# Token mixer with gated recurrence, compressed-key attention and forgetting attention, with residual

A Trainium2 kernel in raw Bass, and a series of changes to it. Each change is traced through the code, then its result is given.

The kernel projects a 512-token input chunk by chunk on the tensor engine, with operands split into high and low parts, and feeds the results to a linear recurrence, a three-branch attention and a forgetting attention before the output projection. Outside the compressed-key branch, attention runs in units of one entry of `heads` and one 128-token tile, 64 units in a first pass and 32 in a second. In each step the tensor engine makes scores for unit `s`, transposes probabilities of unit `s - 3` and multiplies values of unit `s - 5`, while the vector engine takes row maxima and the scalar engine takes exponentials. Scores use four PSUM banks, transposed probabilities two (`PT`) and head outputs two (`OUT`), with SBUF rings `probs` of four slots and `pT` of three. Counting semaphores such as `p_ready`, `pT_ready`, `av_done` and `head_done` order the engines, and `link` makes an engine wait for its own last instruction.

## The inputs

The reference program's inputs, by name, type and shape:

~~~text
x: float32 [1, 512, 1024]
norm_g: float32 [1, 1024]
w_in: float32 [1, 1024, 4896]
w_out: float32 [1, 1536, 1024]
conv_w: float32 [1, 4, 512]
conv_b: float32 [1, 512]
lru_wa: float32 [1, 8, 64, 64]
lru_ba: float32 [1, 512]
lru_wx: float32 [1, 8, 64, 64]
lru_bx: float32 [1, 512]
lru_lambda: float32 [1, 512]
nsa_q_g: float32 [1, 64]
nsa_k_g: float32 [1, 3, 64]
cmp_pe_k: float32 [1, 32, 64]
cmp_pe_v: float32 [1, 32, 64]
cmp_wk: float32 [1, 32, 64, 64]
cmp_wv: float32 [1, 32, 64, 64]
nsa_gate_b: float32 [1, 24]
fox_q_g: float32 [1, 64]
fox_k_g: float32 [1, 64]
fox_f_b: float32 [1, 8]
~~~

## The kernel

This version passes the check below. Parts that the changes do not touch are left out, as marked.

~~~python
from contextlib import ExitStack
import numpy as np
import concourse.bass as bass
from concourse import mybir
F32 = mybir.dt.float32
F32R = mybir.dt.float32r
BF16 = mybir.dt.bfloat16
ACT = mybir.ActivationFunctionType
ALU = mybir.AluOpType
AX = mybir.AxisListType
P = 128
SEQ, D = 512, 1024
HD = 64
KT = D // P
NT = SEQ // P
LRU_T = 512 // P
HEADS = 8
KVH = 2
GROUP = HEADS // KVH
CMP_LEN, CMP_STRIDE = 32, 16
N_CMP = (SEQ - CMP_LEN) // CMP_STRIDE + 1
CMP_PAD = 32
CONV = 4
D_MIX = 1536
ET = D_MIX // P
EPS = 1e-6
NEG = -1e30
CHUNKS = ([("u", j) for j in range(4)] + [("fg", 0), ("kc", 0), ("vc", 0), ("ks", 0), ("kw", 0)]
# ... lines 29 to 31 left out
N_IN = len(CHUNKS)
N_STREAM = N_IN + ET
AT = {x: c for c, x in enumerate(CHUNKS)}
NORMED = [c for c, (kind, _) in enumerate(CHUNKS) if kind in ("ks", "kw", "nq", "fq", "fk")]
TOKEN_MAJOR = ("vn", "vf")
NSA_END = AT["zl", 3] + 1
FOX_END = AT["zn", 3] + 1
RAW, HL = 2, 4
AHEAD = 3
T_LAG, V_LAG = 3, 5
S_RING, P_RING, PT_RING, M_RING = 4, 4, 3, 8
COLS = {"u": 0, "zl": 512, "nq": 1024, "kc": 1536, "vc": 1664, "ks": 1792, "vs": 1920, "kw": 2048, "vw": 2176,
        "gl": 2304, "zn": 2328, "fq": 2840, "fk": 3352, "vf": 3864, "fl": 4376, "zf": 4384}
CH = {}
# ... lines 46 to 51 left out
CH_W = _at
IDENT, BLOCK, CAUSAL, CMPMASK, CONST_W = 0, P, 2 * P, 3 * P, 3 * P + NT * CMP_PAD
FIRST_Z = AT["zn", 0]
TAIL_AT = (AT["ks", 0], AT["kw", 0], AT["vn", 0], AT["vn", 1])
GAIN = {"ks": "ks_g", "kw": "kw_g", "nq": "nq_g", "fq": "fq_g", "fk": "fk_g"}
def program(nc, xT, x_tok, w_in, w_out, chan, const, lru_w, cmp_w, out):
    ctx = ExitStack()
    with ctx:
        def sem(name):
            return ctx.enter_context(nc.semaphore(name))
        def sb(name, shape, dt=F32, where=ctx):
            return where.enter_context(nc.sbuf_tensor(name, shape, dt))
# ... lines 64 to 67 left out
        chn = sb("chn", [P, CH_W])
        ident, block_mean = (cst[:, o:o + P] for o in (IDENT, BLOCK))
        ones = sb("ones", [P, P])
        ident_b = sb("ident_b", [P, P], BF16)
# ... lines 72 to 103 left out
        with ExitStack() as v:
            xh = sb("xh", [P, KT, SEQ], F32R, v)
            xl = sb("xl", [P, KT, SEQ], F32R, v)
            with ExitStack() as m:
# ... lines 108 to 115 left out
                    x_raw = sb("x_raw", [P, KT, SEQ], F32, w)
                with ExitStack() as w:
                    u_pad = sb("u_pad", [P, LRU_T, SEQ + CONV - 1], F32, w)
                    xc = sb("xc", [P, LRU_T, SEQ], F32, w)
                    tau = sb("tau", [P, LRU_T, SEQ], F32, w)
                    ig = sb("ig", [P, LRU_T, SEQ], F32, w)
                    lru_w_sb = sb("lru_w_sb", [P, 2, LRU_T, P], F32, w)
                with ExitStack() as w:
                    v_fox = sb("v_fox", [P, NT, HEADS * HD], F32, w)
                    o_fox = sb("o_fox", [P, NT, HEADS * HD], F32, w)
                    head_out = sb("head_out", [P, NT * HD], F32, w)
                    probs = sb("probs", [P, P_RING, SEQ], F32, w)
                    pT = sb("pT", [P, PT_RING, SEQ], F32, w)
            with ExitStack() as m:
                q_fox = sb("q_fox", [P, HEADS, SEQ], F32R, m)
                kh_fox = sb("kh_fox", [P, HEADS, SEQ], F32R, m)
                kl_fox = sb("kl_fox", [P, HEADS, SEQ], F32R, m)
            with ExitStack() as m:
                yh = sb("yh", [P, ET, SEQ], F32R, m)
                yl = sb("yl", [P, ET, SEQ], F32R, m)
        with ExitStack() as v:
            x_res = sb("x_res", [P, NT, D], F32, v)
            y_out = sb("y_out", [P, NT, D], F32, v)
        bank = [ctx.enter_context(nc.psum_tensor(f"bank{i}", [P, SEQ], F32)) for i in range(8)]
        PROJ = (bank[0], bank[1])
        AUX_A, AUX_B, MEAN = bank[2], bank[3], bank[4]
        NORM_W = bank[5]
        SCORE = (bank[4], bank[5], bank[6], bank[0])
        PT = (bank[7], bank[1])
        PTB = len(PT)
        OUT = (bank[2], bank[3])
        x_loaded = [sem(f"x_loaded{k}") for k in range(KT)]
        const_loaded, chan_loaded = sem("const_loaded"), sem("chan_loaded")
        lru_w_loaded, cmp_w_loaded = sem("lru_w_loaded"), sem("cmp_w_loaded")
        raw_loaded = [sem(f"raw_loaded{i}") for i in range(RAW)]
        wh_ready, wl_ready, w_used = sem("wh_ready"), sem("wl_ready"), sem("w_used")
        xh_ready, xl_ready, x_sq = sem("xh_ready"), sem("xl_ready"), sem("x_sq")
        x_sq_used = sem("x_sq_used")
        std_ready = sem("std_ready")
        rstd_ready, rstd_T, rcol_ready = sem("rstd_ready"), sem("rstd_T"), sem("rcol_ready")
        small_consts = sem("small_consts")
        proj_done, proj_read = sem("proj_done"), sem("proj_read")
        conv_first, conv_done = sem("conv_first"), sem("conv_done")
        lru_gates, lru_sig, lru_tau = sem("lru_gates"), sem("lru_sig"), sem("lru_tau")
        lam_act, csp_ready = sem("lam_act"), sem("csp_ready")
        zl_sig, zl_done, sel_ready = sem("zl_sig"), sem("zl_done"), sem("sel_ready")
        ones_ready = sem("ones_ready")
        lru_sqrt, lru_seed = sem("lru_sqrt"), sem("lru_seed")
        lru_ix, lru_ixs, lru_h = sem("lru_ix"), sem("lru_ixs"), sem("lru_h")
        fg_act, gates_T, gates_ready, c_ready = sem("fg_act"), sem("gates_T"), sem("gates_ready"), sem("c_ready")
        kv_shifted = [sem("kv_shifted_k"), sem("kv_shifted_v")]
        kv_pe_ready, cmp_prod = sem("kv_pe_ready"), sem("cmp_prod")
        cmp_evac, cmp_sq, cmp_mean, cmp_std = sem("cmp_evac"), sem("cmp_sq"), sem("cmp_mean"), sem("cmp_std")
        k_cmp_n, k_cmp_hr, k_cmp_ready = sem("k_cmp_n"), sem("k_cmp_hr"), sem("k_cmp_ready")
        v_cmp_T, v_cmp_ready = sem("v_cmp_T"), sem("v_cmp_ready")
        sq_ready, norm_mean, norm_seed = sem("sq_ready"), sem("norm_mean"), sem("norm_seed")
        normed, h_ready, l_ready, stacked = sem("normed"), sem("h_ready"), sem("l_ready"), sem("stacked")
        cmp_s, cmp_shift, cmp_exp, cmp_p = sem("cmp_s"), sem("cmp_shift"), sem("cmp_exp"), sem("cmp_p")
        cmp_pT, cmp_pT_sb, cmp_o, cmp_o_read = sem("cmp_pT"), sem("cmp_pT_sb"), sem("cmp_o"), sem("cmp_o_read")
        s_ready, max_ready, p_ready = sem("s_ready"), sem("max_ready"), sem("p_ready")
        pT_ready, pT_dve, pT_act = sem("pT_ready"), sem("pT_dve"), sem("pT_act")
        av_done, head_done = sem("av_done"), sem("head_done")
        oT_ready, z_sig, y_ready = sem("oT_ready"), sem("z_sig"), sem("y_ready")
        yh_ready, yl_ready = sem("yh_ready"), sem("yl_ready")
        out_sum, out_ready, res_loaded, stored = sem("out_sum"), sem("out_ready"), sem("res_loaded"), sem("stored")
        def chain(eng, name):
            s, n = sem(name), [0]
            def link(ins):
                n[0] += 1
                ins.then_inc(s, 1)
                eng().wait_ge(s, n[0])
            return link
        def proj_units(c):
            return sum(1 if k not in TOKEN_MAJOR else NT if j % 2 == 0 else 0 for k, j in CHUNKS[:c])
        def nth_normed(c):
            return NORMED.index(c)
        def stack_copies(c):
            return sum(4 if CHUNKS[x][0] in ("nq", "fq") else 8 for x in NORMED[:c])
        def wait_slot(eng, c):
            k = c - HL
            if k >= N_IN:
                eng.wait_ge(w_used, k - N_IN + 1)
            elif k >= 0:
                eng.wait_ge(proj_done, proj_units(k + 1))
        heads = [("nsa", h, b) for h in range(HEADS) for b in (1, 2)] + [("fox", h, 0) for h in range(HEADS)]
        NSA_UNITS, UNITS = 2 * HEADS * NT, len(heads) * NT
        def scores_of(u):
            group, h, b = heads[u // NT]
            if group == "nsa":
                k = 2 * (b - 1) + h // GROUP
                return q_nsa[:, h, :], kh_nsa[:, k, :], kl_nsa[:, k, :]
            return q_fox[:, h, :], kh_fox[:, h, :], kl_fox[:, h, :]
        def values_of(u):
            group, h, b = heads[u // NT]
            if group == "nsa":
                k = 2 * (b - 1) + h // GROUP
                return v_nsa[:, :, k * HD:(k + 1) * HD]
            return v_fox[:, :, h * HD:(h + 1) * HD]
        def by_token(ap):
            return ap.rearrange("p (t q) -> p t q", t=NT)
        def wait_pT(eng, u):
            if u % NT == NT - 1:
                eng.wait_ge(pT_act, u // NT + 1)
            else:
                eng.wait_ge(pT_dve, 3 * (u // NT) + u % NT + 1)
        def steps(first, last):
            return [(s, (lambda u: u if first <= u < last else None)) for s in range(first, last + V_LAG + 2)]
        block = ctx.enter_context(nc.Block())
        @block.sync
        def _(sp):
            def load_w(c):
                if c >= N_STREAM:
                    return
                if c >= RAW:
                    sp.wait_ge(wl_ready, c - RAW + 1)
                src = w_in[c] if c < N_IN else w_out[c - N_IN]
                sp.dma_start(raw[:, c % RAW, :], src).then_inc(raw_loaded[c % RAW], 16)
# ... lines 233 to 253 left out
            def pair_up(i):
                sp.wait_ge(proj_read, proj_units(AT["kc" if i == 0 else "vc", 0]) + 1)
                if i == 1:
                    sp.wait_ge(kv_pe_ready, 1)
                for g in range(KVH):
                    half = slice(g * HD, (g + 1) * HD)
                    sp.dma_start(kv_pair[0:HD, g, :], kv_cm[half, i, :]).then_inc(kv_shifted[i], 16)
                    sp.dma_start(kv_pair[HD:P, g, 0:SEQ - 1], kv_cm[half, i, 1:SEQ]).then_inc(kv_shifted[i], 16)
# ... lines 262 to 313 left out
        def _(act):
            link = chain(lambda: act, "act_chain")
            def split(c):
                if c >= N_STREAM:
                    return
                act.wait_ge(raw_loaded[c % RAW], 16 * (c // RAW + 1))
                wait_slot(act, c)
                act.activation(wh[:, c % HL, :], raw[:, c % RAW, :], ACT.Copy).then_inc(wh_ready, 1)
            def ch(name, j=0):
                return chn[:, CH[name] + j:CH[name] + j + 1]
            def rsqrt_seed(x, scale, y, y2, w, rows=P):
                big = scale != 1.0
                link(act.activation(y, x, ACT.Ln, bias=(eps64 if big else eps1)[0:rows, :], scale=scale))
                link(act.activation(y, y, ACT.Exp, scale=-0.5))
                act.activation(y2, y, ACT.Square)
                return act.activation(w, x, ACT.Identity, bias=half_eps[0:rows, int(big):int(big) + 1],
                                      scale=-0.5 * scale)
# ... lines 331 to 347 left out
            def after(c):
# ... lines 349 to 363 left out
                if c in NORMED:
# ... lines 365 to 367 left out
                    if n == 0:
                        act.wait_ge(c_ready, 1)
                    if n >= 1:
                        act.wait_ge(normed, n)
                    rsqrt_seed(MEAN[:, :], 64.0 if eighth else 1.0, std[:, :], work[:, :],
                               NORM_W[:, :]).then_inc(norm_seed, 1)
                    act.wait_ge(normed, n + 1)
                    if n >= 1:
                        act.wait_ge(stacked, 16 * stack_copies(n))
                    act.activation(h_stage[:, :], qr[:, n % 2, :], ACT.Copy).then_inc(h_ready, 1)
            def z_gate(c):
                i = c - FIRST_Z
                act.wait_ge(proj_read, proj_units(c) + 1)
                if i >= 1:
                    act.wait_ge(y_ready, i)
                act.activation(sq[:, :], qr[:, i % 2, :], ACT.Sigmoid).then_inc(z_sig, 1)
            def unit_exp(u):
                v, t = divmod(u, NT)
                act.wait_ge(max_ready, u + 1)
                if u >= P_RING:
                    act.wait_ge(pT_ready, u - P_RING + 1)
                if v >= 3:
                    act.wait_ge(head_done, v - 2)
                n = (t + 1) * P
                act.activation(probs[:, u % P_RING, 0:n], SCORE[u % S_RING][:, 0:n], ACT.Exp,
                               bias=negmax[:, u % M_RING:u % M_RING + 1],
                               accum_out=rsum[:, v % 3, t:t + 1]).then_inc(p_ready, 1)
            def attention(first, last):
                for s, inside in steps(first, last):
                    u = inside(s - T_LAG)
                    if u is not None and u % NT == NT - 1:
                        act.wait_ge(pT_ready, u + 1)
                        if u >= PT_RING:
                            act.wait_ge(av_done, u - PT_RING + 1)
                        act.activation(pT[:, u % PT_RING, :], PT[u % PTB][:, :], ACT.Copy).then_inc(pT_act, 1)
                    if inside(s) is not None:
                        unit_exp(s)
            act.wait_ge(chan_loaded, 16)
            for k in range(KT):
                act.wait_ge(x_loaded[k], 16)
                act.activation(xh[:, k, :], x_raw[:, k, :], ACT.Copy, scale=ch("norm_g", k)).then_inc(xh_ready, 1)
            for c in range(AHEAD):
                split(c)
            act.wait_ge(small_consts, 1)
            act.wait_ge(x_sq_used, KT)
            act.activation(rstd_bc[:, :], MEAN[:, :], ACT.Sqrt, bias=eps1[:, :], scale=1.0 / D).then_inc(std_ready, 1)
            lam = chn[:, CH["lam"]:CH["lam"] + LRU_T]
            act.preload_act_table_set("natural_log_exp_and_others")
            link(act.activation(csp[:, 1, :], lam, ACT.Abs))
            link(act.activation(csp[:, 1, :], csp[:, 1, :], ACT.Exp, scale=-1.0))
            act.activation(csp[:, 1, :], csp[:, 1, :], ACT.Ln, bias=one1[:, :]).then_inc(lam_act, 1)
            for c in range(NSA_END):
                split(c + AHEAD)
                before(c)
                if c >= 1:
                    after(c - 1)
                if c == AT["kc", 0]:
                    act.wait_ge(lru_tau, LRU_T)
                    act.wait_ge(conv_done, LRU_T)
                    for j in range(LRU_T):
                        act.activation(u_pad[:, j, 0:SEQ], tau[:, j, :], ACT.Sqrt, scale=4.0).then_inc(lru_sqrt, 1)
                    act.preload_act_table_set("natural_log_exp_and_others")
                    for j in range(LRU_T):
                        act.wait_ge(lru_ix, j + 1)
                        link(act.activation(xc[:, j, :], tau[:, j, :], ACT.Ln, bias=one1[:, :]))
                        act.activation(xc[:, j, :], xc[:, j, :], ACT.Exp, scale=-1.0).then_inc(lru_seed, 1)
# ... lines 434 to 442 left out
                if c == AT["vn", 0]:
                    act.wait_ge(k_cmp_n, 1)
                    for half in (slice(0, HD), slice(HD, P)):
                        act.activation(k_cmp_h[half, :, :], k_cmp[:, :, :], ACT.Copy).then_inc(k_cmp_hr, 1)
                if CHUNKS[c][0] == "zl":
                    t = CHUNKS[c][1]
# ... lines 449 to 462 left out
            for e in range(LRU_T):
                act.activation(yh[:, e, :], y_lru[:, e, :], ACT.Copy).then_inc(yh_ready, 1)
            for e in range(4):
                act.activation(by_token(yh[:, LRU_T + e, :]), o_nsa[:, :, e * P:(e + 1) * P],
                               ACT.Copy).then_inc(yh_ready, 1)
            for c in range(FOX_END, N_IN):
                split(c + AHEAD)
                z_gate(c)
                i = c - FIRST_Z
                act.wait_ge(y_ready, i + 1)
                act.activation(yh[:, LRU_T + i, :], qr[:, i % 2, :], ACT.Copy).then_inc(yh_ready, 1)
            for e in range(ET):
                split(N_IN + e + AHEAD)
        @block.vector
        def _(dve):
            link = chain(lambda: dve, "dve_chain")
            def ch(name, j=0):
                return chn[:, CH[name] + j:CH[name] + j + 1]
            def evac(c):
                kind, j = CHUNKS[c]
                if kind in TOKEN_MAJOR:
                    if j % 2:
                        return
                    for t in range(NT):
# ... lines 487 to 490 left out
                        else:
                            dst = v_fox[:, t, j * P:(j + 2) * P]
                        dve.tensor_scalar(dst, PROJ[unit % 2][:, 0:2 * P], rstd_col[:, t:t + 1], None,
                                          ALU.mult).then_inc(proj_read, 1)
                    return
# ... lines 496 to 506 left out
                elif kind in ("zn", "zf"):
                    i = c - FIRST_Z
                    dst = qr[:, i % 2, :]
                    if i == 0:
                        dve.wait_ge(l_ready, len(NORMED))
                    elif kind == "zn" and i >= 2:
                        dve.wait_ge(y_ready, i - 1)
# ... lines 514 to 570 left out
            def branch_gates():
                dve.wait_ge(gates_T, 1)
                dve.tensor_copy(gates[:, :, :], AUX_A[:, 0:NT * 64].rearrange("p (t c) -> p t c", t=NT)
                                [:, :, 32:32 + 3 * HEADS]).then_inc(gates_ready, 1)
            def lru_tail(j):
                t, h, g, d = tau[:, j, :], u_pad[:, j, 0:SEQ], ig[:, j, :], xc[:, j, :]
                dve.wait_ge(lru_seed, j + 1)
                dve.wait_ge(lru_ixs, j + 1)
                link(dve.scalar_tensor_tensor(h, t, 1.0, d, ALU.add, ALU.mult))
                link(dve.scalar_tensor_tensor(d, h, 2.0, d, ALU.subtract, ALU.mult))
                link(dve.scalar_tensor_tensor(t, t, 1.0, d, ALU.subtract, ALU.mult))
                link(dve.scalar_tensor_tensor(g, g, -1.0, d, ALU.mult, ALU.mult))
                dve.tensor_tensor_scan(h, t, g, 0.0, ALU.mult, ALU.add).then_inc(lru_h, 1)
            def pair_pe(i):
                dve.wait_ge(kv_shifted[i], 64)
                if i == 1:
                    dve.wait_ge(cmp_prod, 1)
                pairs = kv_pair[:, :, :].rearrange("p g (n j two) -> p g n j two", j=8, two=2)
                for part in range(2):
                    o = CH["pe_k" if i == 0 else "pe_v"] + 8 * part
                    for g in range(KVH):
                        pe_row = chn[:, o:o + 8].unsqueeze(1).broadcast_to([P, SEQ // 16, 8])
                        ins = dve.tensor_tensor(kv_pe[:, part, g, :, :], pairs[:, g, :, :, 0], pe_row, ALU.add)
                ins.then_inc(kv_pe_ready, 1)
            def cmp_out(i):
                dve.wait_ge(cmp_prod, i + 1)
                dve.wait_ge(small_consts, 1)
                src = (AUX_A if i == 0 else AUX_B)[0:HD, 0:KVH * CMP_PAD].rearrange("p (g n) -> p g n", g=KVH)
                dve.tensor_copy((k_cmp if i == 0 else v_cmp)[:, :, 0:N_CMP], src[:, :, 0:N_CMP]).then_inc(cmp_evac, 1)
            def cmp_norm():
                dve.wait_ge(cmp_std, 1)
                kc, ks, ky, kw = (x[:, :, :].rearrange("p g n -> p (g n)") for x in (k_cmp, k_cmp_sq, k_cmp_y, k_cmp_w))
                link(dve.tensor_tensor(ks, ks, kw, ALU.mult))
                link(dve.scalar_tensor_tensor(ky, ks, 1.5, ky, ALU.add, ALU.mult))
                dve.scalar_tensor_tensor(kc, kc, ch("kcmp_g")[0:HD], ky, ALU.mult, ALU.mult).then_inc(k_cmp_n, 1)
                dve.wait_ge(k_cmp_hr, 2)
                for half in (slice(0, HD), slice(HD, P)):
                    dve.tensor_tensor(k_cmp_l[half, :, :], k_cmp[:, :, :], k_cmp_h[0:HD, :, :].bitcast(F32),
                                      ALU.subtract).then_inc(k_cmp_ready, 1)
            def cmp_values():
                dve.wait_ge(v_cmp_T, 1)
                for g in range(KVH):
                    for r in range(GROUP):
                        dve.tensor_copy(v_blocks[32 * r:32 * r + 32, g, r * HD:(r + 1) * HD],
                                        AUX_B[0:CMP_PAD, g * HD:(g + 1) * HD]).then_inc(v_cmp_ready, 1)
            def cmp_probs(t):
# ... lines 617 to 626 left out
                link(dve.tensor_reduce(mx, p3, AX.X, ALU.max))
                link(dve.tensor_scalar(mx, mx, NEG / 10, None, ALU.max))
                dve.tensor_tensor(p3, p3, mx.unsqueeze(2).broadcast_to([P, HEADS, CMP_PAD]),
                                  ALU.subtract).then_inc(cmp_shift, 1)
# ... lines 631 to 633 left out
                link(dve.tensor_reduce(sm, p3, AX.X, ALU.add))
                link(dve.tensor_scalar(sm, sm, 1e-30, None, ALU.max))
                link(dve.reciprocal(rc, sm))
                link(dve.tensor_tensor(rc, rc, gates[:, t, 0:3 * HEADS:3], ALU.mult))
                dve.tensor_tensor(p3, p3, rc.unsqueeze(2).broadcast_to([P, HEADS, CMP_PAD]),
                                  ALU.mult).then_inc(cmp_p, 1)
            def cmp_transposed(t):
                dve.wait_ge(cmp_pT, t + 1)
                if t == 0:
                    dve.wait_ge(normed, 6)
                if t >= 1:
                    dve.wait_ge(cmp_o, t)
                dve.tensor_copy(std[:, 0:2 * P], PT[0][:, 0:2 * P]).then_inc(cmp_pT_sb, 1)
            def cmp_out_read(t):
                dve.wait_ge(cmp_o, t + 1)
                dve.tensor_copy(o_nsa[:, t, :], OUT[t % 2][:, :]).then_inc(cmp_o_read, 1)
            def z_times_o(c):
                i = c - FIRST_Z
                z = qr[:, i % 2, :]
                dve.wait_ge(oT_ready, i + 1)
                dve.wait_ge(z_sig, i + 1)
                link(dve.tensor_tensor(z, z, sq[:, :], ALU.mult))
                o = by_token(OUT[i % 2][:, :])
                if i < 4:
                    dst = o_nsa[:, :, i * P:(i + 1) * P]
                else:
                    dst = by_token(z)
                dve.tensor_tensor(dst, by_token(z), o, ALU.mult).then_inc(y_ready, 1)
            def finish_head(v):
                group, h, b = heads[v]
                dve.wait_ge(av_done, NT * (v + 1))
                if v >= 1:
                    dve.wait_ge(head_done, v)
                link(dve.reciprocal(rcp[:, 0, :], rsum[:, v % 3, :]))
                o = OUT[v % 2][:, 0:NT * HD].rearrange("p (t d) -> p t d", t=NT)
                if group == "nsa":
                    if v == 0:
                        dve.wait_ge(cmp_o_read, NT)
                    link(dve.tensor_tensor(rcp[:, 0, :], rcp[:, 0, :], gates[:, :, 3 * h + b], ALU.mult))
                    scaled = head_out[:, :].rearrange("p (t d) -> p t d", t=NT)
                    link(dve.tensor_tensor(scaled, o, rcp[:, 0, :].unsqueeze(2).broadcast_to([P, NT, HD]), ALU.mult))
                    acc = o_nsa[:, :, h * HD:(h + 1) * HD]
                    dve.tensor_tensor(acc, acc, scaled, ALU.add).then_inc(head_done, 1)
                else:
                    dve.tensor_tensor(o_fox[:, :, h * HD:(h + 1) * HD], o,
                                      rcp[:, 0, :].unsqueeze(2).broadcast_to([P, NT, HD]),
                                      ALU.mult).then_inc(head_done, 1)
            def attention(first, last):
                for s, inside in steps(first, last):
                    if inside(s) is not None:
                        n = (s % NT + 1) * P
                        dve.wait_ge(s_ready, s + 1)
                        if s >= M_RING:
                            dve.wait_ge(p_ready, s - M_RING + 1)
                        dve.tensor_reduce(negmax[:, s % M_RING:s % M_RING + 1], SCORE[s % S_RING][:, 0:n], AX.X,
                                          ALU.max, negate=True).then_inc(max_ready, 1)
                    u = inside(s - T_LAG)
                    if u is not None and u % NT < NT - 1:
                        n = (u % NT + 1) * P
                        dve.wait_ge(pT_ready, u + 1)
                        if u >= PT_RING:
                            dve.wait_ge(av_done, u - PT_RING + 1)
                        dve.tensor_copy(pT[:, u % PT_RING, 0:n], PT[u % PTB][:, 0:n]).then_inc(pT_dve, 1)
                    u = inside(s - V_LAG - 1)
                    if u is not None and u % NT == NT - 1:
                        finish_head(u // NT)
            dve.wait_ge(chan_loaded, 16)
            for k in range(KT):
                dve.wait_ge(x_loaded[k], 16)
                if k >= 2:
                    dve.wait_ge(x_sq_used, k - 1)
                dve.tensor_tensor(qr[:, k % 2, :], x_raw[:, k, :], x_raw[:, k, :], ALU.mult).then_inc(x_sq, 1)
                dve.wait_ge(xh_ready, k + 1)
                dve.scalar_tensor_tensor(xl[:, k, :], x_raw[:, k, :], ch("norm_g", k), xh[:, k, :].bitcast(F32),
                                         ALU.mult, ALU.subtract).then_inc(xl_ready, 1)
            dve.wait_ge(const_loaded, 16)
            dve.tensor_copy(ident_b[:, :], ident)
            dve.tensor_copy(mask_b[:, :], cst[:, CAUSAL:CAUSAL + P])
            sel = work[0:96, 0:HEADS]
            link(dve.tensor_tensor(sel, cst[0:96, IDENT:IDENT + HEADS], cst[0:96, IDENT + 32:IDENT + 32 + HEADS],
                                   ALU.add))
            link(dve.tensor_tensor(sel, sel, cst[0:96, IDENT + 64:IDENT + 64 + HEADS], ALU.add))
            dve.tensor_copy(head_sel[:, :, :], sel.unsqueeze(2).broadcast_to([96, HEADS, P])).then_inc(sel_ready, 1)
            dve.wait_ge(lam_act, 1)
            lam = chn[:, CH["lam"]:CH["lam"] + LRU_T]
            link(dve.tensor_scalar(csp[:, 0, :], lam, -1.0, 0.0, ALU.mult, ALU.max))
            link(dve.tensor_tensor(csp[:, 0, :], csp[:, 0, :], csp[:, 1, :], ALU.add))
            dve.tensor_scalar(csp[:, 0, :], csp[:, 0, :], 4.0, None, ALU.mult).then_inc(csp_ready, 1)
            dve.wait_ge(x_sq_used, KT)
            dve.memset(u_pad[:, :, 0:CONV - 1], 0.0)
            dve.wait_ge(std_ready, 1)
            dve.reciprocal(rstd_bc[:, :], rstd_bc[:, :]).then_inc(rstd_ready, 1)
# ... lines 726 to 780 left out
            for t in range(NT):
                for half in range(2):
                    dve.wait_ge(out_sum, 2 * t + half + 1)
                    cols = slice(half * 512, (half + 1) * 512)
                    dve.tensor_tensor(y_out[:, t, cols], bank[2 * t + half][:, :], x_res[:, t, cols],
                                      ALU.add).then_inc(out_ready, 1)
        @block.tensor
        def _(pe):
            def project(c):
                kind, j = CHUNKS[c]
                slot = c % HL
                if kind in TOKEN_MAJOR:
# ... lines 793 to 797 left out
                    for t in range(NT):
# ... lines 799 to 803 left out
                        for k in range(KT):
                            pe.matmul(dst, xh[:, k, toks], hi[:, k], start=(k == 0), stop=False)
                            pe.matmul(dst, xh[:, k, toks], lo[:, k], start=False, stop=False)
                            mm = pe.matmul(dst, xl[:, k, toks], hi[:, k], start=False, stop=(k == KT - 1))
                        if t < NT - 1:
                            mm.then_inc(proj_done, 1)
                    mm.then_inc(proj_done, 1)
                    return
                unit = proj_units(c)
# ... lines 813 to 817 left out
                for k in range(KT):
# ... lines 819 to 822 left out
                    pe.matmul(dst, hi, xl[:, k, :], start=False, stop=False)
                    mm = pe.matmul(dst, lo, xh[:, k, :], start=False, stop=(k == KT - 1))
                mm.then_inc(proj_done, 1)
            def head_mean(c):
                n = nth_normed(c)
                pe.wait_ge(sq_ready, n + 1)
                if n >= 1:
                    pe.wait_ge(norm_seed, n)
                pe.matmul(MEAN[:, :], block_mean, sq[:, :], start=True, stop=True).then_inc(norm_mean, 1)
            def gates_of(j):
                pe.wait_ge(conv_done, j + 1)
                if j >= 1:
                    pe.wait_ge(lru_sig, 2 * j)
                if j == 0:
                    pe.wait_ge(lru_w_loaded, 16)
                pe.matmul(AUX_A[:, :], lru_w_sb[:, 0, j, :], xc[:, j, :], start=True, stop=True)
                pe.matmul(AUX_B[:, :], lru_w_sb[:, 1, j, :], xc[:, j, :], start=True, stop=True)\
                    .then_inc(lru_gates, 1)
            def compress(i):
                pe.wait_ge(kv_pe_ready, i + 1)
                pe.wait_ge(cmp_w_loaded, 16)
                dst = (AUX_A if i == 0 else AUX_B)[0:HD, 0:KVH * CMP_PAD].rearrange("p (g n) -> p g n", g=KVH)
                for j in range(CMP_LEN // 2):
                    part = j // 8
                    mm = pe.matmul(dst[:, :, 0:N_CMP], cmp_w_sb[:, i, j, :],
                                   kv_pe[:, part, :, part:part + N_CMP, j % 8],
                                   start=(j == 0), stop=(j == CMP_LEN // 2 - 1))
                mm.then_inc(cmp_prod, 1)
            def cmp_scores(t):
                if t == 0:
# ... lines 853 to 858 left out
                for h in range(HEADS):
                    dst = SCORE[t % 2][:, h * CMP_PAD:(h + 1) * CMP_PAD]
                    q = q_nsa[:, h, t * P:(t + 1) * P]
                    pe.matmul(dst, q, k_cmp_h[:, h // GROUP, :], start=True, stop=False)
                    mm = pe.matmul(dst, q, k_cmp_l[:, h // GROUP, :], start=False, stop=True)
                mm.then_inc(cmp_s, 1)
            def cmp_transpose(t):
                pe.wait_ge(cmp_p, t + 1)
                if t >= 1:
                    pe.wait_ge(cmp_pT_sb, t)
                for g in range(KVH):
                    mm = pe.transpose(PT[0][:, g * P:(g + 1) * P], qr[:, t % 2, g * P:(g + 1) * P], ident)
                mm.then_inc(cmp_pT, 1)
            def cmp_values(t):
                pe.wait_ge(cmp_pT_sb, t + 1)
                if t >= 2:
                    pe.wait_ge(cmp_o_read, t - 1)
                for g in range(KVH):
                    mm = pe.matmul(OUT[t % 2][:, g * GROUP * HD:(g + 1) * GROUP * HD], std[:, g * P:(g + 1) * P],
                                   v_blocks[:, g, :], start=True, stop=True)
                mm.then_inc(cmp_o, 1)
            def unit_scores(u):
                v, t = divmod(u, NT)
                n = (t + 1) * P
                q, kh, kl = scores_of(u)
                if u >= S_RING:
                    pe.wait_ge(p_ready, u - S_RING + 1)
                dst, q = SCORE[u % S_RING], q[:, t * P:(t + 1) * P]
                pe.matmul(dst[:, 0:n], q, kh[:, 0:n], start=True, stop=False)
                pe.matmul(dst[:, t * P:n], ident_b[:, :], mask_b[:, :], start=False, stop=False)
                if heads[v][0] == "fox":
                    pe.matmul(dst[:, 0:n], head_sel[:, heads[v][1], :], c_parts[:, 0:n], start=False, stop=False)
                pe.matmul(dst[:, 0:n], q, kl[:, 0:n], start=False, stop=True).then_inc(s_ready, 1)
            def unit_transpose(u):
                pe.wait_ge(p_ready, u + 1)
                if u >= PTB:
                    wait_pT(pe, u - PTB)
                for j in range(u % NT + 1):
                    cols = slice(j * P, (j + 1) * P)
                    mm = pe.transpose(PT[u % PTB][:, cols], probs[:, u % P_RING, cols], ident)
                mm.then_inc(pT_ready, 1)
            def unit_values(u):
                v, t = divmod(u, NT)
                wait_pT(pe, u)
                if v >= 2 and t == 0:
                    pe.wait_ge(head_done, v - 1)
                val = values_of(u)
                for j in range(t + 1):
                    mm = pe.matmul(OUT[v % 2][:, t * HD:(t + 1) * HD], pT[:, u % PT_RING, j * P:(j + 1) * P], val[:, j, :],
                                   start=(j == 0), stop=(j == t))
                mm.then_inc(av_done, 1)
            def attention(first, last):
                for s, inside in steps(first, last):
                    if inside(s) is not None:
                        unit_scores(s)
                    if inside(s - T_LAG) is not None:
                        unit_transpose(s - T_LAG)
                    if inside(s - V_LAG) is not None:
                        unit_values(s - V_LAG)
            pe.wait_ge(ones_ready, 1)
            for k in range(KT):
                pe.wait_ge(x_sq, k + 1)
                pe.matmul(MEAN[:, :], ones[:, :], qr[:, k % 2, :], start=(k == 0),
                          stop=(k == KT - 1)).then_inc(x_sq_used, 1)
            for c in range(NSA_END):
                project(c)
                if c >= 1 and CHUNKS[c - 1][0] == "u":
                    gates_of(CHUNKS[c - 1][1])
                if c >= 1 and c - 1 in NORMED:
                    head_mean(c - 1)
                if c == AT["kc", 0]:
# ... lines 930 to 932 left out
                    for t in range(NT):
                        mm = pe.transpose(AUX_B[:, t * P:(t + 1) * P], rstd_bc[:, t * P:(t + 1) * P], ident)
                    mm.then_inc(rstd_T, 1)
                if c == AT["vc", 0]:
                    pe.wait_ge(fg_act, 1)
                    for t in range(NT):
                        mm = pe.transpose(AUX_A[:, t * 64:(t + 1) * 64], std[0:64, t * P:(t + 1) * P], ident[0:64, 0:64])
                    mm.then_inc(gates_T, 1)
                if c == AT["kw", 0]:
                    pe.wait_ge(gates_ready, 1)
# ... lines 943 to 951 left out
                if c == AT["nq", 3]:
                    pe.wait_ge(cmp_evac, 2)
                    for g in range(KVH):
                        mm = pe.transpose(AUX_B[0:CMP_PAD, g * HD:(g + 1) * HD], v_cmp[:, g, :], ident[0:HD, 0:HD])
                    mm.then_inc(v_cmp_T, 1)
                if CHUNKS[c][0] == "zl":
                    t = CHUNKS[c][1]
# ... lines 959 to 968 left out
            wait_pT(pe, NSA_UNITS - 1)
            pe.wait_ge(head_done, 2 * HEADS)
            def o_transposed(c):
                i = c - FIRST_Z
                if i >= 2:
                    pe.wait_ge(y_ready, i - 1)
                src = o_nsa if i < 4 else o_fox
                for t in range(NT):
                    mm = pe.transpose(OUT[i % 2][:, t * P:(t + 1) * P], src[:, t, (i % 4) * P:(i % 4 + 1) * P], ident)
                mm.then_inc(oT_ready, 1)
            for c in range(NSA_END, FOX_END):
                project(c)
                if c - 1 in NORMED:
                    head_mean(c - 1)
                if CHUNKS[c][0] == "zn":
                    o_transposed(c)
            pe.wait_ge(stacked, 16 * stack_copies(len(NORMED)))
            pe.wait_ge(proj_read, proj_units(FOX_END))
            pe.wait_ge(normed, len(NORMED))
            pe.wait_ge(y_ready, 4)
            pe.wait_ge(c_ready, 1)
            attention(NSA_UNITS, UNITS)
            pe.wait_ge(head_done, len(heads))
            for c in range(FOX_END, N_IN):
                project(c)
# ... lines 994 to 996 left out
            for e in range(ET):
# ... lines 998 to 1000 left out
                for t in range(NT):
                    toks = slice(t * P, (t + 1) * P)
                    for half in range(2):
                        dst = bank[2 * t + half][:, :]
                        cols = slice(half * 512, (half + 1) * 512)
                        pe.matmul(dst, yh[:, e, toks], wh[:, c % HL, cols], start=(e == 0), stop=False)
                        pe.matmul(dst, yh[:, e, toks], wl[:, c % HL, cols], start=False, stop=False)
                        mm = pe.matmul(dst, yl[:, e, toks], wh[:, c % HL, cols], start=False, stop=(e == ET - 1))
                        if e == ET - 1:
                            mm.then_inc(out_sum, 1)
                if e < ET - 1:
                    mm.then_inc(w_used, 1)
def pack(x, norm_g, w_in, w_out, conv_w, conv_b, lru_wa, lru_ba, lru_wx, lru_bx, lru_lambda, nsa_q_g, nsa_k_g,
         cmp_pe_k, cmp_pe_v, cmp_wk, cmp_wv, nsa_gate_b, fox_q_g, fox_k_g, fox_f_b):
# ... lines 1015 to 1026 left out
    def put(name, a):
        a = np.asarray(a)
        chan[0:a.shape[0], CH[name]:CH[name] + a.shape[1]] = a
# ... lines 1030 to 1033 left out
    for name, a in (("nq_g", nsa_q_g[0]), ("kcmp_g", nsa_k_g[0, 0]), ("ks_g", nsa_k_g[0, 1]), ("kw_g", nsa_k_g[0, 2]),
                    ("fq_g", fox_q_g[0]), ("fk_g", fox_k_g[0])):
        put(name, np.concatenate([a, a])[:, None])
    chan[0:HEADS, CH["fg_b"]] = fox_f_b[0]
    chan[32:32 + 3 * HEADS, CH["fg_b"]] = nsa_gate_b[0]
# ... lines 1039 to 1054 left out
def constants():
    c = np.zeros((P, CONST_W), np.float32)
    i = np.arange(P)
    c[:, IDENT:IDENT + P] = np.eye(P)
    c[:, BLOCK:BLOCK + P] = (i[:, None] // HD == i[None, :] // HD) / HD
    c[:, CAUSAL:CAUSAL + P] = np.where(i[None, :] > i[:, None], NEG, 0.0)
    n = np.arange(CMP_PAD)
    for t in range(NT):
        seen = (n[None, :] * CMP_STRIDE + CMP_LEN - 1 <= (t * P + i)[:, None]) & (n[None, :] < N_CMP)
        c[:, CMPMASK + t * CMP_PAD:CMPMASK + (t + 1) * CMP_PAD] = np.where(seen, 0.0, NEG)
    return c
def kernel(**inputs):
# ... lines 1067 to 1070 left out
    for name, a in pack(**{k: np.asarray(v) for k, v in inputs.items()}).items():
        a = np.ascontiguousarray(a)
        arrays[f"in_{name}"] = a
        args.append(nc.dram_tensor(f"in_{name}", a.shape, mybir.dt.from_np(a.dtype), kind="ExternalInput").ap())
    y = nc.dram_tensor("out_y", (SEQ, D), F32, kind="ExternalOutput").ap()
# ... lines 1076 to 1079 left out
~~~

## The check

Each version is built for the chip and then run in the instruction-level simulator with its race detector on. The run must end, and the outputs must be finite and agree with the reference within bounds. A version can fail by a data race (a PSUM bank conflict among them), a semaphore race, a deadlock, NaN or inf, wrong values, a read of memory that it has not written, or a refusal by the build. The simulator fills memory that was never written with NaN and refuses most reads of bytes that still belong to an earlier tile.

## Change 1, to the kernel above

This one passes the check and is taken as given; a later change starts from it.

~~~diff
--- before.py
+++ after.py
@@ -891,11 +891,11 @@
                 pe.matmul(dst[:, 0:n], q, kl[:, 0:n], start=False, stop=True).then_inc(s_ready, 1)
             def unit_transpose(u):
                 pe.wait_ge(p_ready, u + 1)
-                if u >= PTB:
-                    wait_pT(pe, u - PTB)
+                if u >= 2:
+                    wait_pT(pe, u - 2)
                 for j in range(u % NT + 1):
                     cols = slice(j * P, (j + 1) * P)
-                    mm = pe.transpose(PT[u % PTB][:, cols], probs[:, u % P_RING, cols], ident)
+                    mm = pe.transpose(PT[u % 2][:, cols], probs[:, u % P_RING, cols], ident)
                 mm.then_inc(pT_ready, 1)
             def unit_values(u):
                 v, t = divmod(u, NT)
~~~

## Change 2, to the kernel above

~~~diff
--- before.py
+++ after.py
@@ -394,6 +394,8 @@
                                accum_out=rsum[:, v % 3, t:t + 1]).then_inc(p_ready, 1)
             def attention(first, last):
                 for s, inside in steps(first, last):
+                    if inside(s) is not None:
+                        unit_exp(s)
                     u = inside(s - T_LAG)
                     if u is not None and u % NT == NT - 1:
                         act.wait_ge(pT_ready, u + 1)
~~~

The change adds a call of `unit_exp(s)` at the top of each step of the scalar engine's `attention`, before the `pT` copy, and leaves the existing call after it in place. Two things are to be checked: whether the waits in the earlier call can be met before that step's `pT_act` increment, and whether `p_ready` advances by the count per unit that its waiters assume.

At step `s` the first call waits for `max_ready` at `s + 1`, `pT_ready` at `s - 3` and `head_done` at `v - 2`. The copy in that step is for unit `s - 3`, and the tensor engine first asks for its `pT_act` in step `s + 2`, in `unit_transpose(s - 1)` and `unit_values(s - 3)`. The scores of unit `s` head step `s`, so the first call's waits close no circle.

Each call ends in `.then_inc(p_ready, 1)`, so a unit adds 2 where `unit_transpose` assumes 1 in `pe.wait_ge(p_ready, u + 1)`. Unit 1 could be transposed after unit 0's two increments.

A fault comes earlier, in step 0. Both calls write `probs[:, 0, 0:128]`. The second asks only for `max_ready` at 1, already met; `u >= P_RING` and `v >= 3` are false, and no `link` stands between. The Trainium skill's page on ScalarE activation LUTs says that back-to-back ACTIVATEs overlap, so the second write is unordered against the first. Both are meant to store the same exponentials, so their order alone changes no value; the early and doubled counts would harm a chip.

Verdict: it fails with a data race.

Result: the version failed with a data race.

~~~text
RaceCondition: Single-core race (core 0)
WRITE(probs) without proper synchronization with prior op WRITE(probs) which is Activation instruction #118, but this WRITE is only synchronized with Activation instructions through #117.
Prior Instruction I-695 : ACT Activation wait:S[max_ready]>=1 out=[dt.float32@probs_set:[[2048, 128], [1, 128]], dt.float32@rsum_set:[[12, 128], [1, 1]]] in=[dt.float32@bank4_set:[[512, 128], [1, 128]], dt.float32@negmax_set:[[8, 128], [1, 1]], 1, 0] func=ActivationFunctionType.Exp  update:S[p_ready]++1
Current Instruction I-697 : ACT Activation wait:S[max_ready]>=1 out=[dt.float32@probs_set:[[2048, 128], [1, 128]], dt.float32@rsum_set:[[12, 128], [1, 1]]] in=[dt.float32@bank4_set:[[512, 128], [1, 128]], dt.float32@negmax_set:[[8, 128], [1, 1]], 1, 0] func=ActivationFunctionType.Exp  update:S[p_ready]++1
~~~

## Change 3, on top of change 1

~~~diff
--- before.py
+++ after.py
@@ -142,7 +142,6 @@
         NORM_W = bank[5]
         SCORE = (bank[4], bank[5], bank[6], bank[0])
         PT = (bank[7], bank[1])
-        PTB = len(PT)
         OUT = (bank[2], bank[3])
         x_loaded = [sem(f"x_loaded{k}") for k in range(KT)]
         const_loaded, chan_loaded = sem("const_loaded"), sem("chan_loaded")
@@ -394,14 +393,14 @@
                                accum_out=rsum[:, v % 3, t:t + 1]).then_inc(p_ready, 1)
             def attention(first, last):
                 for s, inside in steps(first, last):
+                    if inside(s) is not None:
+                        unit_exp(s)
                     u = inside(s - T_LAG)
                     if u is not None and u % NT == NT - 1:
                         act.wait_ge(pT_ready, u + 1)
                         if u >= PT_RING:
                             act.wait_ge(av_done, u - PT_RING + 1)
-                        act.activation(pT[:, u % PT_RING, :], PT[u % PTB][:, :], ACT.Copy).then_inc(pT_act, 1)
-                    if inside(s) is not None:
-                        unit_exp(s)
+                        act.activation(pT[:, u % PT_RING, :], PT[u % 2][:, :], ACT.Copy).then_inc(pT_act, 1)
             act.wait_ge(chan_loaded, 16)
             for k in range(KT):
                 act.wait_ge(x_loaded[k], 16)
@@ -693,7 +692,7 @@
                         dve.wait_ge(pT_ready, u + 1)
                         if u >= PT_RING:
                             dve.wait_ge(av_done, u - PT_RING + 1)
-                        dve.tensor_copy(pT[:, u % PT_RING, 0:n], PT[u % PTB][:, 0:n]).then_inc(pT_dve, 1)
+                        dve.tensor_copy(pT[:, u % PT_RING, 0:n], PT[u % 2][:, 0:n]).then_inc(pT_dve, 1)
                     u = inside(s - V_LAG - 1)
                     if u is not None and u % NT == NT - 1:
                         finish_head(u // NT)
~~~

The change removes `PTB`, writes 2 in its place in both `pT` copies, and moves `unit_exp(s)` ahead of the copy in the scalar engine's `attention`. Two things are to be checked: whether the waits in `unit_exp(s)` can be met before that step's `pT_act` increment, and whether every index into `PT` is defined and selects the same bank for a unit on all three engines.

`unit_exp(s)` waits for `max_ready` at `s + 1`, `pT_ready` at `s - 3` and `head_done` at `v - 2`. The maximum needs `unit_scores(s)`, which opens the tensor engine's step `s`. Unit `s - 4` is transposed in step `s - 1`, and head `v - 3` ends in the vector engine's step `4v - 3`. Through step `s - 1` the tensor engine's highest `wait_pT` is for unit `s - 6`, copied in step `s - 3`. The copy of step `s`, for unit `s - 3`, is first wanted in step `s + 2`. The exponential therefore never waits on the copy behind it. They share no buffer: one uses `probs`, `rsum`, `negmax` and a `SCORE` bank, the other `pT` and a `PT` bank.

`PT` holds `bank[7]` and `bank[1]`. In the version it starts from, `unit_transpose` already writes `PT[u % 2]`, and both copies now read `PT[u % 2]`: even units use `bank[7]`, odd units `bank[1]`. The guard `wait_pT(pe, u - 2)` waits for the copy that last read that bank. No printed line reads `PTB` any more.

Verdict: it passes the check.

Result: the version passed the check.

## Change 4, to the kernel above

~~~diff
--- before.py
+++ after.py
@@ -662,8 +662,6 @@
             def finish_head(v):
                 group, h, b = heads[v]
                 dve.wait_ge(av_done, NT * (v + 1))
-                if v >= 1:
-                    dve.wait_ge(head_done, v)
                 link(dve.reciprocal(rcp[:, 0, :], rsum[:, v % 3, :]))
                 o = OUT[v % 2][:, 0:NT * HD].rearrange("p (t d) -> p t d", t=NT)
                 if group == "nsa":
~~~

The change removes from `finish_head` the vector engine's wait on `head_done` for the previous head. Two things are to be checked: whether the previous head's final reads of `rcp` and `head_out` are ordered before this head overwrites those buffers, and whether the previous head's write to `o_nsa` is ordered before a later head's read of the same columns.

For the "nsa" heads, 0 to 15, the last reader of `rcp` is the multiply into `scaled`, and `link` waits for it. The final add reads `head_out`; the next head refills it only after two linked instructions behind that add. For the "fox" heads, 16 to 23, the final multiply itself reads `rcp` and only increments `head_done`.

Heads `2h` and `2h + 1` share columns of `o_nsa`. Three `link` waits stand between the first head's add and the second's, so that place holds.

The break is `rcp` at head 23. `finish_head(22)` runs in step 97 and `finish_head(23)` in step 101. No maxima remain after step 95, and unit 95 is copied by the scalar engine, so head 23's reciprocal directly follows head 22's multiply. Its one wait, `av_done` at 96, rests on `unit_values`, where unit 92 asked `head_done` for 22, covering heads 0 to 21. Nothing before this reciprocal waits for head 22's multiply. The Trainium skill's VectorE page says the gap between operations is not a data-visibility fence, so the reciprocal's write to `rcp` is unordered against that read.

Verdict: it fails with a data race.

Result: the version failed with a data race.

~~~text
RaceCondition: Single-core race (core 0)
WRITE(rcp) without proper synchronization with prior op READ(rcp) which is DVE instruction #496, but this WRITE is only synchronized with DVE instructions through #495.
Prior Instruction I-2558 : DVE TensorTensor wait:S[dve_chain]>=157 out=[dt.float32@o_fox_set+384:[[2048, 128], [512, 4], [1, 64]]] in=[dt.float32@bank2_set:[[512, 128], [1, 256]], dt.float32@rcp_set:[[8, 128], [1, 4], [0, 64]]] op=AluOpType.mult  update:S[head_done]++1
Current Instruction I-2560 : DVE Reciprocal wait:S[av_done]>=96 out=[dt.float32@rcp_set:[[8, 128], [1, 4]]] in=[dt.float32@rsum_set+8:[[12, 128], [1, 4]]]  update:S[dve_chain]++1
~~~
